# A change to a kernel

A Trainium2 kernel in raw Bass. Each change is traced through the code before it is run; then its result is given, and at the end why.

## The inputs

From the reference program:

~~~python
D_MODEL = 1024
BATCH = 1
SEQ = 512
DEPTH = 2
N_A = DEPTH // 2
N_B = DEPTH - N_A
POOL_WINDOWS = (2, 4, 8, 16)
POOL_GROUPS = len(POOL_WINDOWS)
GROUP_W = D_MODEL // POOL_GROUPS
MLA_HEADS = 8
QK_NOPE = 128
QK_ROPE = 64
V_HEAD = 128
Q_RANK = 768
KV_RANK = 256
ROPE_THETA = 10000.0
ATTN_SCALE = 1.0 / math.sqrt(QK_NOPE + QK_ROPE)
Q_BLOCK = 128
PEER_HEADS = 8
N_KEYS = 128
N_EXPERTS = N_KEYS * N_KEYS
PEER_TOPK = 16
PEER_DQ = 256
PEER_DHALF = PEER_DQ // 2
TOKEN_CHUNK = 128
PLE_DIM = 256
EPS = 1e-6
kernel_name = 'yoco_pool_mla_peer_ple_trunk'
_drawn_inputs = setup_inputs
def setup_inputs(seed: int = 0) -> dict:
    key = jax.random.key(seed)
    ks = jax.random.split(key, 24)
    f32 = jnp.float32
    def nrm(k, shape, fan_in):
        return jax.random.normal(k, shape, f32) * (fan_in ** -0.5)
    def gain(k, shape):
        return 1.0 + 0.02 * jax.random.normal(k, shape, f32)
    D = D_MODEL
    return {
        'x': jax.random.normal(ks[0], (BATCH, SEQ, D), f32),
        'p': jax.random.normal(ks[1], (DEPTH, BATCH, SEQ, PLE_DIM), f32),
        'positions': jax.random.randint(ks[2], (BATCH, 1), 0, 1024, jnp.int32) + jnp.arange(SEQ, dtype=jnp.int32)[None, :],
        'mix_norm': gain(ks[3], (DEPTH, D)),
        'ffn_norm': gain(ks[4], (DEPTH, D)),
        'pool_w': nrm(ks[5], (N_A, POOL_GROUPS, GROUP_W, GROUP_W), GROUP_W),
        'pool_scale': gain(ks[6], (N_A, D)),
        'kv_in_norm': gain(ks[7], (D,)),
        'w_dkv': nrm(ks[8], (D, KV_RANK + QK_ROPE), D),
        'kv_norm': gain(ks[9], (KV_RANK,)),
        'w_ukv': nrm(ks[10], (KV_RANK, MLA_HEADS * (QK_NOPE + V_HEAD)), KV_RANK),
        'w_dq': nrm(ks[11], (N_B, D, Q_RANK), D),
        'q_norm': gain(ks[12], (N_B, Q_RANK)),
        'w_uq': nrm(ks[13], (N_B, Q_RANK, MLA_HEADS * (QK_NOPE + QK_ROPE)), Q_RANK),
        'w_o': nrm(ks[14], (N_B, MLA_HEADS * V_HEAD, D), MLA_HEADS * V_HEAD),
        'peer_wq': nrm(ks[15], (DEPTH, D, PEER_HEADS * PEER_DQ), D),
        'peer_keys': nrm(ks[16], (DEPTH, PEER_HEADS, 2, N_KEYS, PEER_DHALF), PEER_DHALF),
        'peer_u': nrm(ks[17], (DEPTH, N_EXPERTS, D), D),
        'peer_v': nrm(ks[18], (DEPTH, N_EXPERTS, D), PEER_HEADS),
        'ple_norm': gain(ks[19], (DEPTH, D)),
        'ple_wg': nrm(ks[20], (DEPTH, D, D), D),
        'ple_wp': nrm(ks[21], (DEPTH, PLE_DIM, D), PLE_DIM),
        'final_norm': gain(ks[22], (D,)),
    }
def setup_inputs(seed=0):
    import zlib
    import numpy as np
    out = dict(_drawn_inputs(seed))
    spreads = {}
    factors = {'kv_in_norm': 8.0, 'kv_norm': 7.98, 'q_norm': 8.0, 'ple_norm': 7.437, 'final_norm': 2.819}
    for name, (base, spread) in spreads.items():
        noise = np.random.default_rng([zlib.crc32(name.encode()), seed]).standard_normal(out[name].shape)
        drawn = base * np.exp(spread * noise) if base else spread * noise
        out[name] = __import__('jax').numpy.asarray(drawn.astype(out[name].dtype))
    for name, factor in factors.items():
        out[name] = (out[name] * factor).astype(out[name].dtype)
    return out
~~~

## The kernel

This version passes the check below. Parts that the changes do not touch are left out, as marked.

~~~python
import numpy as np
import concourse.bass as bass
from concourse import mybir
from contextlib import ExitStack
F32 = mybir.dt.float32
BF16 = mybir.dt.bfloat16
I32 = mybir.dt.int32
U32 = mybir.dt.uint32
ALU = mybir.AluOpType
ACT = mybir.ActivationFunctionType
AX = mybir.AxisListType.X
P = 128
S, D, DEPTH = 512, 1024, 2
NC = S // P
DB = D // P
PAIRS = DEPTH * NC
WINDOWS = (2, 4, 8, 16)
GW = D // len(WINDOWS)
H, NOPE, ROPE, VH = 8, 128, 64, 128
# ... lines 20 to 26 left out
PLE = 256
# ... lines 28 to 30 left out
PIECE = 2048
GROUP = 2
SLOTS = 9
DIAGS = 7
GATHERS = PAIRS * KSEL
LATE = 12
# ... lines 37 to 42 stand in the diff
C_WIDTH = C_EPS + 1
FULL_ROWS, SHORT = 4, 4
FULL = FULL_ROWS * TOPK
CANDS = FULL + (TOPK - FULL_ROWS) * SHORT
G_KV, G_MIX1, G_PLE, G_CKV, G_Q = 0, DB, 2 * DB, 4 * DB, 4 * DB + KVR // P
# ... lines 48 to 66 left out
PLACED = [
    ((
        ("asks0", 0, 1, (0, 6, 8)), ("rank_b", 0, 1, (0, 3)), ("rank_c", 0, 1, (8, 11)),
        ("pool", 1, 1, (13, 14, 15, 18, 19)), ("fnorm", 1, 1, (21, 22, 24)),
        ("asks1", 0, 2, (25, 30, 36, 41, 50, 53)), ("rank_d", 0, 1, (46, 53)), ("rank_e", 0, 1, (63, 66)),
        ("pool", 2, 2, (61, 64, 64, 68, 71, 75, 78)), ("asks0", 1, 1, (81, 84, 86, 90, 94, 96)),
        ("rank0", 1, 1, (101, 114)),
    ),
# ... lines 75 to 88 stand in the diff
    ),
# ... lines 90 to 96 stand in the diff
    ),
# ... lines 98 to 104 stand in the diff
        ("uq", 6, 2, (119, 121, 123, 125, 127)),
    ),
# ... lines 107 to 113 stand in the diff
    ),
# ... lines 115 to 121 stand in the diff
    ),
# ... lines 123 to 129 stand in the diff
     "..............................................................DD"),
]
def in_order(stages):
# ... lines 133 to 141 left out
for _st in START:
    PARTS[_st] = PARTS.get(_st, 0) + STARTED[_st[0]]
SCHEDULE = in_order(START + [st[:3] for sts, _ in PLACED for st in sts] + END)
START_PARTS = [(st, part) for st in START for part in range(STARTED[st[0]])]
# ... lines 146 to 153 stand in the diff
        "dq": dict(normed=n, m_copied=1, b_copied=1, t_filled=n, t_copied=n),
        "uq": dict(m_copied=1, b_copied=1),
        "uqp": dict(m_copied=1, b_copied=1, t_filled=n, t_copied=n),
        "heads": dict(m_copied=2),
        "wo": dict(x_ready=n),
        "residual": dict(x_ready=1),
# ... lines 160 to 168 stand in the diff
def totals():
    count, at = {}, {}
    for st in SCHEDULE:
        at[st[:2]] = dict(count)
# ... lines 173 to 183 left out
def before(name, stage, g0):
    return AT[stage, g0].get(name, 0)
PIECES = {}
for _stage, _g, _n in SCHEDULE:
    for _w, _is in USES.get(_stage, []):
        for _i in _is:
            PIECES[_w, _g, _i] = len(PIECES)
FIRST_PIECES = sum(len(ids) for st in START for _, ids in USES.get(st[0], []))
# ... lines 192 to 199 stand in the diff
    for (name, g0, i), n in PIECES.items():
        kept = [groups for kept_name, groups in KEPT if name == kept_name and g0 in groups and i < 4]
        held = HELD.get((name, i), ((), None, None))
        if kept or g0 in held[0]:
# ... lines 204 to 210 stand in the diff
            found.append(("slot", FIRST_SLOT + n - 1, 0, None, False))
        else:
            r = len(ringed)
            found.append(("ring", r % RING, r // RING, ringed[r - RING] if r >= RING else None, False))
            ringed.append(n)
        if (name, g0) == ("wq", 2) and i < 4:
            last_wq = n
    return found
HOMES = homes()
def placed_parts(g):
    placed = [[] for _ in range(KSEL)]
    for name, g0, n, units in PLACED[g][0]:
# ... lines 223 to 262 left out
def run_between(stages, gather, close_pair=None):
    running, spread = {}, []
# ... lines 265 to 276 left out
        stage, g0, n = st
# ... lines 278 to 298 left out
def trunk(nc, consts, pools, gcols, gains, positions, x, pT, uv, near, far, weights, keys, out):
    ctx = ExitStack()
    with ctx:
        def sb(name, shape, dt=F32):
            return ctx.enter_context(nc.sbuf_tensor(name, shape, dt))
        def sem(name):
            return ctx.enter_context(nc.semaphore(name))
        W2 = GROUP * P
        X = sb("X", [P, NC, D])
        KV = sb("KV", [P, 2 * NC * D])
        KT = KV[:, 0:NC * D].rearrange("p (h s) -> p h s", h=H)
        V = KV[:, NC * D:2 * NC * D].rearrange("p (c d) -> p c d", c=NC)
# ... lines 311 to 321 stand in the diff
        TU = sb("TU", [P, DB, W2])
# ... lines 323 to 337 stand in the diff
        act_a = sb("act_a", [P, SLOTS])
        w = sb("w", [P, SLOTS])
        idx = sb("idx", [P, RANKED, KSEL], I32)
        gate = sb("gate", [P, RANKED, KSEL])
        top = sb("top", [P, GROUP, PH, 2, TOPK])
# ... lines 343 to 359 left out
        ident = cst[:, C_IDENT:C_IDENT + P]
# ... lines 361 to 366 left out
        acc = ps("acc", D)
        M = ps("M", D)
        T = ps("T", D)
        B = ps("B", D)
        MB = (M, B)
        blocks = "p (b t) -> p b t"
        sq_out = A[:, 1, D // 2:D].bitcast(BF16)
        HN = [SD[:, 0:D], SD[:, D:2 * D]]
        SDH = SD[:, :].rearrange("p (a d) -> p a d", a=2)
        scaled, TP = SDH[:, :, 0:D // 2], SDH[:, :, D // 2:D]
        asked = A[:, :, :].rearrange("p a (q t) -> p a q t", q=4)[:, :, 0:2, :]
        ckv = [SD[:, 320 * i:320 * i + KVR] for i in range(2)]
        kpe = [SD[:, 320 * i + KVR:320 * (i + 1)] for i in range(2)]
# ... lines 380 to 385 stand in the diff
        prob = SC[:, :].rearrange("p (k e s) -> p k e s", k=2, e=2)
        probT = SD[:, 0:D].rearrange("p (e s) -> p e s", e=2)
        adiag = SD[:, D:D + 2 * P].rearrange("p (e t) -> p e t", e=2)
# ... lines 389 to 395 stand in the diff
        half_pooled, half_ready = sem("half_pooled"), sem("half_ready")
# ... lines 397 to 407 stand in the diff
        t_filled = sem("t_filled")
        t_copied, m_copied, b_copied = sem("t_copied"), sem("m_copied"), sem("b_copied")
        squared, mixed, pooled = sem("squared"), sem("mixed"), sem("pooled")
        att_scored, att_maxed, att_exped = sem("att_scored"), sem("att_maxed"), sem("att_exped")
        att_normed, att_turned, att_copied, att_out = (sem("att_normed"), sem("att_turned"),
                                                       sem("att_copied"), sem("att_out"))
        gate_shifted, gate_exped = sem("gate_shifted"), sem("gate_exped")
        idx_ready, gate_ready = sem("idx_ready"), sem("gate_ready")
        rows_loaded = [sem(f"rows_loaded{i}") for i in range(SLOTS)]
        dotted_or_added, gelued, weighted = sem("dotted_or_added"), sem("gelued"), sem("weighted")
        diag_ready, pe_added = sem("diag_ready"), sem("pe_added")
        out_ready, out_stored = sem("out_ready"), sem("out_stored")
        dve_steps = sem("dve_steps")
        half_summed, hat_scaled, half_gated, half_added = (sem("half_summed"), sem("hat_scaled"), sem("half_gated"),
                                                           sem("half_added"))
        out_squared, out_biased, out_rooted = sem("out_squared"), sem("out_biased"), sem("out_rooted")
        trig_shifted, trig_done = sem("trig_shifted"), sem("trig_done")
# ... lines 425 to 427 left out
        late_loaded = [sem(f"late_loaded{i}") for i in range(LATE)]
# ... lines 429 to 431 left out
        def used(name, g0, i):
            return PIECES[name, g0, i] + 1
        def norm_number(stage, g0, i=0):
            return before("normed", stage, g0) + i
        block = ctx.enter_context(nc.Block())
        @block.sync
        def _(sp):
            sp.dma_start(X[:, 0, :], x[0:P, :]).then_inc(x_loaded[0], 16)
# ... lines 440 to 451 stand in the diff
                if had is not None and not there:
                    sp.wait_ge(weights_used, had + 1)
                if where == "KV" and not there and i == 0 and g0:
                    free_at = ("fnorm", NC + 2) if name == "ple_wg" else ("asks0", g0)
                    sp.wait_ge(x_ready, before("x_ready", *free_at))
                if not there:
                    src = weights[name, g0 // NC][i]
                    if where == "KT":
                        place_of, src = places[where][h], src.rearrange("p (k c) -> p k c", k=DB)
# ... lines 461 to 485 stand in the diff
        def _(pool):
            nc.gpsimd.memset(diag[0][:], 0.0).then_inc(zeros_ready, 1)
            nc.gpsimd.memset(rooted[:, :], 1.0).then_inc(one_ready, 1)
            for g in range(PAIRS):
                for k in range(KSEL):
# ... lines 491 to 493 left out
                    if n < SLOTS:
                        if s >= FIRST_SLOT:
                            pool.wait_ge(weights_used, s - FIRST_SLOT + 2)
# ... lines 497 to 505 left out
            pool.wait_ge(weights_used, used("ple_wp", PAIRS - 2, 0))
# ... lines 507 to 514 left out
        def _(pe):
            def piece(name, g0, i):
                where, h, loads, _, _ = HOMES[PIECES[name, g0, i]]
                pe.wait_ge(w_loaded[where][h], 16 * (loads + 1))
# ... lines 519 to 530 left out
            def products(g0, n, name, pieces, lhsT, kb, cols, at=lambda i: i * 256):
                for i in pieces:
                    wp = piece(name, g0, i)
                    for ch in range(n):
                        if ch:
                            yield STEP
                        last = product(MB[ch][:, at(i):at(i) + cols], lhsT, ch, wp, kb, cols)
                    last.then_inc(weights_used, 1)
            def wait_mb(stage, g0, n=2):
# ... lines 540 to 564 stand in the diff
                    g = g0 + i
                    pe.wait_ge(mixed, g + 1)
                    pe.wait_ge(later_pools_loaded if g else pools_loaded, 16)
                    if g:
                        pe.wait_ge(t_copied, before("t_copied", "pool", g0) + i)
                    for b in range(DB):
                        wnd = b // 2
                        dst = T[:, b * P:(b + 1) * P]
# ... lines 573 to 577 left out
                    last.then_inc(t_filled, 1)
# ... lines 579 to 581 left out
                    pe.wait_ge(t_copied, before("t_copied", "pool", g0) + i + 1)
                    if i:
                        pe.wait_ge(x_ready, before("x_ready", "pool", g0) + i)
# ... lines 585 to 594 left out
                            last.then_inc(half_pooled, 1)
                    last.then_inc(pooled if i < n - 1 else weights_used, 1)
            def fnorm_stage(g0, n):
# ... lines 598 to 610 stand in the diff
                    pe.wait_ge(t_copied, before("t_copied", "fnorm", g0) + i)
                    transposes(HN[i], DB).then_inc(t_filled, 1)
            def asks_stage(half, g0, n):
                stage, width = f"asks{half}", n * P
                lo = place_of(g0) * P
                if (half, g0) == (0, 1):
                    pe.wait_ge(x_ready, before("x_ready", stage, g0))
                def queries(p):
                    dst, name = ((B, "b_copied"), (M, "m_copied"))[p % 2]
                    if before(name, stage, g0) + p // 2:
                        pe.wait_ge((b_copied, m_copied)[p % 2], before(name, stage, g0) + p // 2)
                    if p == 0:
                        pe.wait_ge(t_copied, before("t_copied", stage, g0))
# ... lines 624 to 631 left out
                    last.then_inc(weights_used, 1)
                def scores(p):
# ... lines 634 to 636 left out
                    pe.wait_ge((b_copied, m_copied)[p % 2], before(name, stage, g0) + p // 2 + 1)
                    if p >= 2:
                        pe.wait_ge(t_copied, before("t_copied", stage, g0) + p - 1)
                    for i in range(n):
                        for e in range(2):
                            at = (p % 2) * 512 + (2 * i + e) * P
                            last = nc.tensor.matmul(T[:, at:at + P], asked[:, p % 2, e, i * P:(i + 1) * P],
                                                    keysT[:, 8 * half + 2 * p + e, :], start=True, stop=True)
                    last.then_inc(t_filled, 1)
# ... lines 646 to 706 left out
            def uq_stage(g0, n):
                pe.wait_ge(t_copied, before("t_copied", "uq", g0))
                wait_mb("uq", g0)
                for q in range(4):
                    wp = piece("w_uq_nope", g0, q)
                    for e in range(2):
                        if e:
                            yield STEP
                        at = (2 * (q % 2) + e) * W2
# ... lines 716 to 731 left out
            def heads_stage(g, n):
# ... lines 733 to 736 left out
                def score(k):
# ... lines 738 to 742 left out
                    for e in range(2):
                        dst, h = B[:, e * 512:e * 512 + width], 2 * k + e
# ... lines 745 to 804 left out
            def wp_stage(g0, n):
                pe.wait_ge(b_copied, before("b_copied", "wp", g0))
# ... lines 807 to 814 left out
            def tail_stage(g0, n):
                t0 = before("t_copied", "tail", g0)
                pe.wait_ge(t_copied, t0)
                for half in range(2):
                    pe.wait_ge(half_summed, half + 1)
                    transposes(X[:, g0 % NC, half * 512:half * 512 + 512], 4, at=half * 512).then_inc(t_filled, 1)
                    if half == 0:
                        warm(5, M, ident)
                    pe.wait_ge(t_copied, t0 + half + 1)
                    for i in (half, half + 2):
                        half_product(0, i, piece("ple_wg", g0, i)).then_inc(weights_used, 1)
                yield
            def add_stage(g0, n):
# ... lines 828 to 830 left out
                for i in range(n):
                    if i:
                        yield STEP
                    for half in range(2):
                        last = product(MB[i][:, half * 512:half * 512 + 512], pt, i,
                                       wp[:, half * 1024:half * 1024 + 1024], 2, 512)
                last.then_inc(weights_used, 1)
                yield
            stages = dict(pool=pool_stage, fnorm=fnorm_stage, asks0=lambda g, n: asks_stage(0, g, n),
# ... lines 840 to 846 stand in the diff
                g, k = divmod(n, KSEL)
                mine = [m for m in range(g * KSEL, (g + 1) * KSEL) if not on_dve(m)]
                if n == mine[0] and g:
                    pe.wait_ge(x_ready, before("x_ready", "residual", g - 1) + 1)
# ... lines 851 to 859 left out
                if n == GATHERS - WARM_LAST:
                    wait_mb("tail", PAIRS - 1, 1)
# ... lines 862 to 865 left out
        def _(act):
            def norms(stage, g0, srcs, width, i=0):
# ... lines 868 to 874 left out
                if n == 0:
                    act.wait_ge(cst_loaded, 16)
                act.wait_ge(squared, n + len(srcs))
                nc.scalar.activation(rms[:, n:n + len(srcs)], ss[:, n:n + len(srcs)], ACT.Sqrt, bias=eps,
                                     scale=1.0 / width).then_inc(normed, len(srcs))
            def rows(g0, n):
                return [X[:, (g0 + i) % NC, :] for i in range(n)]
            def pool_stage(g0, n):
                for i in range(n):
                    act.wait_ge(x_loaded[g0 + i], 16)
                yield from norms("pool", g0, rows(g0, n), D)
# ... lines 886 to 893 stand in the diff
                yield
                if g0 == 0:
                    return
                for i in range(n):
                    yield
                    act.wait_ge(t_filled, before("t_filled", "fnorm", g0) + i + 1)
                    lo = place_of(g0 + i) * P
                    nc.scalar.activation(TT[:, :, lo:lo + P], T[:, :].rearrange(blocks, t=P), ACT.Copy
                                         ).then_inc(t_copied, 1)
            def asks_stage(half, g0, n):
                stage = f"asks{half}"
                for p in range(4):
                    yield
                    act.wait_ge(weights_used, used("wq", g0, 4 * half + p))
                    if p >= 2:
                        act.wait_ge(t_filled, before("t_filled", stage, g0) + p - 1)
                    nc.scalar.activation(asked[:, p % 2, :, 0:n * P],
                                         (B, M)[p % 2][:, :].rearrange("p (e t) -> p e t", e=2)[:, :, 0:n * P],
                                         ACT.Copy).then_inc((b_copied, m_copied)[p % 2], 1)
# ... lines 913 to 916 left out
            def rank_stage(name, g, n):
# ... lines 918 to 921 left out
                if g == 0:
                    r = norm_number("fnorm", 0)
                    act.wait_ge(hp_ready, 1)
# ... lines 925 to 928 left out
            def latent_stage(g0, n):
                act.wait_ge(x_ready, before("x_ready", "latent", g0))
# ... lines 931 to 933 left out
                act.wait_ge(weights_used, used("w_dkv", g0, 0))
# ... lines 935 to 966 left out
            def heads_stage(g, n):
# ... lines 968 to 970 left out
                at = (g % GROUP) * P
# ... lines 972 to 1018 left out
            def tail_stage(g0, n):
# ... lines 1020 to 1024 left out
                for half in range(2):
                    at = slice(half * 512, half * 512 + 512)
# ... lines 1027 to 1042 left out
            stages = dict(pool=pool_stage, fnorm=fnorm_stage, asks0=lambda g, n: asks_stage(0, g, n),
                          asks1=lambda g, n: asks_stage(1, g, n), trig=trig_stage,
# ... lines 1045 to 1051 left out
                          gain=gain_stage)
            def gather(n):
# ... lines 1054 to 1062 left out
                if not on_dve(n):
                    if adds_on_pe(n) == DIAGS:
                        act.wait_ge(pe_warmed, 1)
                    act.wait_ge(weighted, n + 1)
                    if not slot_frees_diag(n) and adds_on_pe(n) > DIAGS:
# ... lines 1068 to 1073 stand in the diff
            act.wait_ge(out_stored, 16 * (NC + 1))
        @block.vector
        def _(dve):
# ... lines 1077 to 1082 left out
            def reciprocal_rms(stage, g0, i=0):
                n = norm_number(stage, g0, i)
                dve.wait_ge(normed, n + 1)
# ... lines 1086 to 1090 left out
            def pool_stage(g0, n):
                def mix(i):
                    g = g0 + i
                    r = reciprocal_rms("pool", g0, i)
                    if g >= 2:
                        dve.wait_ge(t_filled, before("t_filled", "pool", g0) + i)
                    nc.vector.tensor_scalar(hpool[:, g % 2, :], X[:, g, :], r, None, ALU.mult).then_inc(mixed, 1)
                def turned(i):
                    if g0 + i == 0:
                        dve.wait_ge(cols_loaded, 16)
                    dve.wait_ge(t_filled, before("t_filled", "pool", g0) + i + 1)
                    nc.vector.tensor_tensor(
                        TP.rearrange("p a (b t) -> p a b t", t=P), T[:, :].rearrange("p (a b t) -> p a b t", a=2, t=P),
                        gc[:, G_MIX0:G_MIX0 + DB].rearrange("p (a b) -> p a b", a=2).unsqueeze(3)
                        .broadcast_to([P, 2, DB // 2, P]), ALU.mult).then_inc(t_copied, 1)
                def product_done(i):
                    if i < n - 1:
                        dve.wait_ge(pooled, before("pooled", "pool", g0) + i + 1)
# ... lines 1109 to 1115 stand in the diff
                            product_done(0)
                        else:
                            dve.wait_ge(half_pooled, 1)
                        step(nc.vector.tensor_tensor(scaled[:, half, :], M[:, at], pool_scale[:, at], ALU.mult))
                        settle()
                        nc.vector.tensor_tensor(X[:, 0, at], X[:, 0, at], scaled[:, half, :], ALU.add
                                                ).then_inc((half_ready, x_ready)[half], 1)
                def add(i):
# ... lines 1124 to 1130 left out
                    nc.vector.tensor_tensor(Xg, Xg, scaled, ALU.add).then_inc(x_ready, 1)
# ... lines 1132 to 1146 left out
            def fnorm_stage(g0, n):
                yield
                if g0 == 0:
                    for half in range(2):
                        dve.wait_ge(t_filled, before("t_filled", "fnorm", 0) + half + 1)
# ... lines 1152 to 1172 stand in the diff
            def top16(values, left, tops, places):
                step(nc.vector.max(tops[:, 0:8], values))
                settle()
# ... lines 1176 to 1181 left out
            def asks_stage(half, g0, n):
                stage, first = f"asks{half}", place_of(g0)
                yield
                for p in range(4):
                    yield
                    dve.wait_ge(t_filled, before("t_filled", stage, g0) + p + 1)
# ... lines 1188 to 1196 left out
                    found.then_inc(t_copied, 1)
            def rank_stage(name, g, n):
# ... lines 1199 to 1202 left out
                dve.wait_ge(t_copied, before("t_copied", *asks) + h0 % 4 + nh)
# ... lines 1204 to 1270 left out
            def trig_stage(g, n):
# ... lines 1272 to 1282 left out
                for i, ahead in ((0, 0.25), (1, 0.0)):
                    dst = cs[:, i, :, :].rearrange("p c d -> p (c d)")
# ... lines 1285 to 1323 left out
            def latent_stage(g0, n):
# ... lines 1325 to 1331 left out
                for i in range(n):
                    yield
                    dve.wait_ge(t_filled, t0 + i + 1)
                    at = slice(i * P, (i + 1) * P)
# ... lines 1336 to 1510 left out
            stages = dict(pool=pool_stage, fnorm=fnorm_stage, asks0=lambda g, n: asks_stage(0, g, n),
                          asks1=lambda g, n: asks_stage(1, g, n), trig=trig_stage,
# ... lines 1513 to 1518 left out
                          residual=residual_stage, enorm=enorm_stage, add=add_stage, tail=tail_stage,
                          renorm=renorm_stage)
# ... lines 1521 to 1548 left out
            dve.wait_ge(cst_loaded, 16)
# ... lines 1550 to 1576 left out
def kernel(x, p, positions, mix_norm, ffn_norm, pool_w, pool_scale, kv_in_norm, w_dkv, kv_norm, w_ukv,
# ... lines 1578 to 1580 left out
    (x, p, positions, mix_norm, ffn_norm, pool_w, pool_scale, kv_in_norm, w_dkv, kv_norm, w_ukv, w_dq, q_norm, w_uq,
     w_o, peer_wq, peer_keys, peer_u, peer_v, ple_norm, ple_wg, ple_wp, final_norm) = (
        np.asarray(v) for v in (
            x, p, positions, mix_norm, ffn_norm, pool_w, pool_scale, kv_in_norm, w_dkv, kv_norm, w_ukv, w_dq, q_norm,
            w_uq, w_o, peer_wq, peer_keys, peer_u, peer_v, ple_norm, ple_wg, ple_wp, final_norm))
    consts, pools = shape_constants()
    arrays = {
        "consts": consts,
# ... lines 1589 to 1595 stand in the diff
    }
    for l in range(DEPTH):
        arrays[f"uv{l}"] = np.concatenate([peer_u[l], peer_v[l]], axis=1)
# ... lines 1599 to 1631 left out
~~~

## The check

Each version is built for the chip and then run in the instruction-level simulator with its race detector on. The run must end, and the outputs must be finite and agree with the reference within bounds. A version can fail by a data race, a semaphore race, a deadlock, NaN or inf, wrong values, a read of memory that it has not written, or a refusal by the build. The simulator fills memory that was never written with NaN and refuses most reads of bytes that still belong to an earlier tile.

## Change 1, to the kernel above

~~~diff
--- before.py
+++ after.py
@@ -37,6 +37,7 @@
 NEAR = 3 * D // 2
 RANKED = 2
 DESCRIPTORS = 2048
+ROWS = 64
 WARM, WARM_AGAIN, WARM_LAST = 11, 3, 5
 STEP = "step"
 C_IDENT, C_MASK, C_IOTA, C_INV, C_EPS = 0, P, 2 * P, 2 * P + TOPK, 2 * P + TOPK + HALF
@@ -75,14 +76,14 @@
      "..........D....D.D....D.D.D.D.DD.DD....D..............D........D"
      "...D.D.D.D.D.....DDD.DD....DD.....D..D.....D..D..D..D..D..D..D.D"),
     ((
-        ("renorm", 1, 1, (0, 0)), ("residual", 0, 1, (2, 3)), ("rank1", 1, 1, (5, 10)), ("fnorm", 2, 2, (13, 16, 19, 21)),
+        ("renorm", 1, 1, (0, 0, 1)), ("residual", 0, 1, (2, 3)), ("rank1", 1, 1, (5, 10)), ("fnorm", 2, 2, (13, 16, 19, 21)),
         ("asks0", 2, 2, (21, 26, 33, 39, 49, 54)), ("rank0", 2, 1, (61, 71)),
         ("asks1", 2, 2, (65, 70, 76, 83, 89, 98)), ("rank1", 2, 1, (103, 114)), ("trig", 0, 1, (110, 117)),
     ),
      "DDD..........D...D....DDD..D.DDD......D.....D............D.....D"
      "....D.D.....DD.....D.....DD....D...................D...........D"),
     ((
-        ("renorm", 2, 1, (0, 0)), ("residual", 1, 1, (2, 3)), ("enorm", 0, 2, (4, 6, 8, 10)),
+        ("renorm", 2, 1, (0, 0, 1)), ("residual", 1, 1, (2, 3)), ("enorm", 0, 2, (4, 6, 8, 10)),
         ("gates", 0, 2, (12, 17, 24, 26, 32)), ("rank0", 3, 1, (16, 45)), ("add", 0, 2, (35, 40, 43, 43)),
         ("latent", 4, 2, (44, 45, 47, 54, 62, 62, 63)), ("keys", 4, 2, (63, 70, 75)),
         ("dq", 4, 2, (76, 78, 83, 88, 89, 91, 93)), ("rank1", 3, 1, (73, 99)), ("uq", 4, 2, (94, 98, 104, 105, 109)),
@@ -90,7 +91,7 @@
      "DDD....D...D...D...D...D..DD...D.....D....D..........D......D..D"
      "..D..D..D..D..D..D..D..D..D..D.D..D....D..DD..D...D.D..D..D....D"),
     ((
-        ("renorm", 3, 1, (0, 0)), ("residual", 2, 1, (2, 2)), ("uqp", 4, 2, (2, 2, 3, 5, 7, 8)), ("gain", 4, 1, (8, 10)),
+        ("renorm", 3, 1, (0, 0, 1)), ("residual", 2, 1, (2, 2)), ("uqp", 4, 2, (2, 2, 3, 5, 7, 8)),
         ("heads", 4, 1, (8, 10, 12, 15, 19, 21, 23, 25)), ("heads", 5, 1, (25, 26, 29, 32, 35, 37, 39, 40)),
         ("wo", 4, 2, (42, 46, 50, 54, 58)), ("fnorm", 4, 2, (59, 61, 63, 63)),
         ("asks0", 4, 2, (63, 67, 73, 78, 84, 92)), ("rank0", 4, 1, (101, 110)),
@@ -98,7 +99,7 @@
      "DDD...D..D....DD.....D..D..D..D..D.DD..D..D..D..D..D..D..D..D.DD"
      "...D..D..D..D..D..D..D..D..D..D..D........D..D..D..D..D.DDD....D"),
     ((
-        ("renorm", 4, 1, (0, 0)), ("residual", 3, 1, (2, 2)), ("asks1", 4, 2, (4, 7, 10, 17, 24, 29)),
+        ("renorm", 4, 1, (0, 0, 1)), ("residual", 3, 1, (2, 2)), ("asks1", 4, 2, (4, 7, 10, 17, 24, 29)),
         ("rank1", 4, 1, (34, 49)), ("enorm", 2, 2, (38, 40, 42, 43)), ("gates", 2, 2, (44, 53, 56, 58, 66)),
         ("rank0", 5, 1, (59, 82)), ("add", 2, 2, (66, 70, 74, 74)), ("latent", 6, 2, (74, 76, 77, 80, 87, 90, 91)),
         ("keys", 6, 2, (91, 95, 102)), ("rank1", 5, 1, (95, 111)), ("dq", 6, 2, (103, 104, 106, 114, 114, 116, 117)),
@@ -107,7 +108,7 @@
      "DDDDDDDDD...D..D..D......................D..DD......DDDDDDDD...."
      "..DD....D...D.D..........D.D.DD......D.D.D.DD......D..DDDDDDDD.D"),
     ((
-        ("renorm", 5, 1, (0, 0)), ("residual", 4, 1, (2, 2)), ("uqp", 6, 2, (2, 2, 5, 6, 8, 9)),
+        ("renorm", 5, 1, (0, 0, 1)), ("residual", 4, 1, (2, 2)), ("uqp", 6, 2, (2, 2, 5, 6, 8, 9)),
         ("heads", 6, 1, (9, 13, 14, 19, 23, 27, 30, 32)), ("heads", 7, 1, (32, 34, 37, 42, 46, 50, 53, 55)),
         ("wo", 6, 2, (56, 60, 64, 65, 70)), ("fnorm", 6, 2, (71, 73, 75, 76)),
         ("asks0", 6, 2, (76, 80, 86, 91, 96, 103)), ("rank0", 6, 1, (109, 116)),
@@ -115,7 +116,7 @@
      "DDD...D..D..D..D...D..DD...DD..D....D.D.DD..D..D...D..D..DD.D..D"
      "...D..D..D..D......DD.D..D.D..D....D....D....D.....D..D..D...D.D"),
     ((
-        ("renorm", 6, 1, (0, 0)), ("residual", 5, 1, (2, 2)), ("asks1", 6, 2, (3, 3, 6, 13, 20, 25)),
+        ("renorm", 6, 1, (0, 0, 1)), ("residual", 5, 1, (2, 2)), ("asks1", 6, 2, (3, 3, 6, 13, 20, 25)),
         ("gain", 7, 1, (30, 33)),
         ("rank1", 6, 1, (33, 50)), ("enorm", 4, 2, (38, 40, 42, 43)), ("gates", 4, 2, (43, 52, 56, 60, 72)),
         ("rank0", 7, 1, (65, 88)), ("add", 4, 2, (72, 77, 82, 86)), ("rank1", 7, 1, (94, 104)),
@@ -123,7 +124,7 @@
      "DDDDDDD.DD....DD.....D...................D.D...D.....D.D.DDDDD.."
      "........DD.D....................................D...D..........."),
     ((
-        ("renorm", 7, 1, (0, 0)), ("residual", 6, 1, (2, 3)), ("enorm", 6, 1, (3, 6, 9)), ("gates", 6, 1, (10, 12, 14, 16, 19)),
+        ("renorm", 7, 1, (0, 0, 1)), ("residual", 6, 1, (2, 3)), ("enorm", 6, 1, (3, 6, 9)), ("gates", 6, 1, (10, 12, 14, 16, 19)),
         ("add", 6, 1, (19, 23, 26, 28)), ("wp", 7, 1, (30, 32)),
     ),
      "DDD.D.DDDD.DD.D.DDD.....DD......................................"
@@ -146,8 +147,8 @@
 def incs(stage, g0, n):
     second = 1 if n == 2 else 0
     return {
-        "pool": dict(normed=n, t_filled=n, t_copied=n, x_ready=n, pooled=n - 1),
-        "fnorm": dict(normed=n, hp_ready=n, t_filled=n if g0 else 2, t_copied=n if g0 else 2),
+        "pool": dict(normed=n, t_filled=n, t_copied=n, x_ready=n, pooled=n - 1, b_copied=0 if g0 else 1),
+        "fnorm": dict(normed=n, hp_ready=n, t_filled=n if g0 else 2, t_copied=n if g0 else 2, gain_spread=1),
         **{name: dict(idx_ready=1) for name in RANKS},
         "latent": dict(normed=2 * n, hat_ready=n, t_filled=n + 1, t_copied=n + 1, m_copied=1, b_copied=1),
         "keys": dict(m_copied=2, b_copied=2),
@@ -160,9 +161,9 @@
         "enorm": dict(normed=n, hat_ready=n, t_filled=n, t_copied=n),
         "gates": dict(m_copied=1, b_copied=second),
         "add": dict(m_copied=1, b_copied=second, x_ready=n, normed=n if g0 >= NC else 0),
-        "renorm": dict(hp_ready=1),
+        "renorm": dict(hp_ready=1, gain_spread=1),
         "tail": dict(normed=1, t_filled=2, t_copied=2),
-        "gain": dict(m_copied=1),
+        "gain": dict(m_copied=1, gain_spread=1),
         "asks0": dict(b_copied=2, m_copied=2, t_filled=4, t_copied=4),
         "asks1": dict(b_copied=2, m_copied=2, t_filled=4, t_copied=4),
     }.get(stage, {})
@@ -192,8 +193,8 @@
 FIRST_SLOT = SLOTS - FIRST_PIECES + 1
 POOL_HOME = 3
 KEPT = [("pool_w", (0, 1, 2)), ("wq", (1, 2)), ("ple_wg", (4, 6, 7))]
-HELD = {("ple_wg", 1): ((0, 2), "KV", 3), ("w_dkv", 0): ((4, 6), "KT", 0), ("w_dkv", 1): ((4, 6), "small", 0),
-        ("wq", 4): ((0, 2), "extra", 0), ("wq", 5): ((0, 2), "extra", 1),
+HELD = {("ple_wg", 1): ((0, 2), "KV", 3), ("w_dkv", 0): ((4, 6), "KT", 0),
+        ("wq", 4): ((0, 2), "extra", 0), ("wq", 6): ((0, 2), "extra", 2), ("ple_wg", 3): ((0, 2), "extra", 2), ("wq", 5): ((0, 2), "extra", 1),
         ("ple_wg", 0): ((0, 2), "extra", 0), ("ple_wg", 2): ((0, 2), "extra", 1), ("ple_wp", 0): ((4, 6), "extra", 0)}
 def homes():
     found, ringed, loads, last_wq, last_in = [], [], {}, 0, {}
@@ -204,7 +205,7 @@
             where, home = held[1:] if g0 in held[0] else ("KV", POOL_HOME if name == "pool_w" else i)
             first = (held[0] if g0 in held[0] else kept[0])[0]
             loads[where, home] = loads.get((where, home), 0) + (g0 == first)
-            had = last_in.get((where, home)) if where in ("extra", "small") else last_wq if g0 in held[0] else None
+            had = last_in.get((where, home)) if where == "extra" else last_wq if g0 in held[0] else None
             found.append((where, home, loads[where, home] - 1, had, g0 != first))
             last_in[where, home] = n
         elif n < FIRST_PIECES:
@@ -311,11 +312,12 @@
         poolm = KV[:, 0:12 * P].rearrange("p (k w t) -> p k w t", k=3, w=4)
         pool_scale = KV[:, 12 * P:12 * P + D]
         hpool = KV[:, 12 * P + D:12 * P + 3 * D].rearrange("p (i d) -> p i d", i=2)
-        KPE = sb("KPE", [ROPE, S])
+        low_high = sb("KPE", [P, S])
+        KPE = low_high[0:ROPE, :]
+        rows_of_gains = low_high[ROWS:ROWS + 8, :]
         cs = sb("cs", [P, 2, NC, HALF])
         cst = sb("cst", [P, C_WIDTH])
         gc = sb("gc", [P, G_WIDTH])
-        gain = sb("gain", [P, D])
         HP = sb("HP", [P, D])
         A = sb("A", [P, 2, D])
         TT = sb("TT", [P, DB, W2])
@@ -323,15 +325,13 @@
         SC = sb("SC", [P, PIECE])
         SD = sb("SD", [P, PIECE])
         ring = [sb(f"w{i}", [P, PIECE]) for i in range(RING)]
-        extra = [sb(f"extra{i}", [P, PIECE]) for i in range(2)]
-        small = [sb("small", [P, DB * ROPE])]
+        extra = [sb(f"extra{i}", [P, PIECE]) for i in range(3)]
         final_gain = extra[1][:, 0:D]
-        pt = sb("pt", [P, PLE // P, W2])
         ss = sb("ss", [P, TOTAL["normed"]])
         rms = sb("rms", [P, TOTAL["normed"]])
         rstd = sb("rstd", [P, TOTAL["normed"]])
         slot = [sb(f"slot{i}", [P, 2 * D]) for i in range(SLOTS)]
-        places = {"ring": ring, "slot": slot, "extra": extra, "small": small, "KV": [KV[:, i * PIECE:(i + 1) * PIECE] for i in range(4)],
+        places = {"ring": ring, "slot": slot, "extra": extra, "KV": [KV[:, i * PIECE:(i + 1) * PIECE] for i in range(4)],
                   "KT": [KT[:, :, 2 * P:4 * P]]}
         diag = [sb(f"diag{i}", [P, P]) for i in range(DIAGS)]
         a = sb("a", [P, SLOTS])
@@ -380,6 +380,7 @@
         ckvT = SD[:, 640:640 + 2 * W2].rearrange(blocks, b=2)
         qpe = [SD[:, 512 * i:512 * (i + 1)] for i in range(2)]
         rtmp = SD[:, 1536:2048]
+        pt = SD[:, 1536:2048].rearrange(blocks, b=PLE // P)
         QT = TU
         QPT = A[0:ROPE, :, :].rearrange("p a (b t) -> p (a b) t", t=W2)
         keysT = TU[:, :, :].rearrange("p k (a t) -> p (k a) t", t=P)
@@ -389,7 +390,8 @@
         wanted = half_f[:, :, KSEL // 2:KSEL].bitcast(U32)
         apart = SC[:, :].bitcast(U32)
         outs = [TU[:, 4 * i:4 * i + 4, :].rearrange("p b t -> p (b t)") for i in range(2)] + [SD[:, 0:D], SD[:, D:2 * D]]
-        cst_loaded, cols_loaded, scale_loaded = sem("cst_loaded"), sem("cols_loaded"), sem("scale_loaded")
+        cst_loaded, cols_loaded = sem("cst_loaded"), sem("cols_loaded")
+        rows_of_gains_loaded, scale_spread = sem("rows_of_gains_loaded"), sem("scale_spread")
         pools_loaded, positions_loaded, one_ready = sem("pools_loaded"), sem("positions_loaded"), sem("one_ready")
         zeros_ready, pe_warmed = sem("zeros_ready"), sem("pe_warmed")
         later_pools_loaded = sem("later_pools_loaded")
@@ -397,11 +399,11 @@
         x_loaded = [sem(f"x_loaded{c}") for c in range(NC)]
         w_loaded = {"ring": [sem(f"ring_loaded{i}") for i in range(RING)],
                     "KV": [sem(f"kept_loaded{i}") for i in range(4)], "KT": [sem("held_loaded")],
-                    "extra": [sem(f"extra_loaded{i}") for i in range(2)], "small": [sem("small_loaded")],
+                    "extra": [sem(f"extra_loaded{i}") for i in range(3)],
                     "slot": [sem(f"slot_loaded{i}") for i in range(SLOTS)]}
         keys_loaded = sem("keys_loaded")
         pt_loaded = sem("pt_loaded")
-        gain_loaded, gain_spread = sem("gain_loaded"), sem("gain_spread")
+        gain_spread = sem("gain_spread")
         weights_used, last_embedded = sem("weights_used"), sem("last_embedded")
         normed = sem("normed")
         hat_ready, hp_ready, x_ready = sem("hat_ready"), sem("hp_ready"), sem("x_ready")
@@ -440,12 +442,16 @@
             sp.dma_start(cst[:], consts).then_inc(cst_loaded, 16)
             sp.dma_start(KV[:, 0:4 * P], pools[:, 0:4 * P]).then_inc(pools_loaded, 16)
             sp.dma_start(gc[:], gcols).then_inc(cols_loaded, 16)
+            sp.dma_start(rows_of_gains, gains).then_inc(rows_of_gains_loaded, 16)
             groups = 0
             for (name, g0, i), n in PIECES.items():
                 if name == "ple_wp":
                     width, c = GROUP * P, g0 % NC
                     if groups:
                         sp.wait_ge(weights_used, last_wp)
+                    if g0 < PAIRS - GROUP:
+                        normed_by = "fnorm", g0 + GROUP
+                        sp.wait_ge(t_filled, before("t_filled", *normed_by) + GROUP)
                     sp.dma_start(pt[:, :, 0:width], pT[g0 // NC, :, :, c * P:c * P + width]).then_inc(pt_loaded, 16)
                     groups, last_wp = groups + 1, n + 1
                 where, h, loads, had, there = HOMES[n]
@@ -461,25 +467,15 @@
                     else:
                         place_of = places[where][h][:, 0:src.shape[1]]
                     sp.dma_start(place_of, src).then_inc(w_loaded[where][h], 16)
-                if n == 0:
-                    sp.dma_start(pool_scale, gains[0:1, :].broadcast_to([P, D])).then_inc(scale_loaded, 16)
                 if name == "wq" and i == (1 if g0 else 0) and g0 in KEY_GROUPS:
                     if g0:
                         sp.wait_ge(x_ready, before("x_ready", "fnorm", g0))
                     sp.dma_start(TU[:, :, :], keys[g0 // NC]).then_inc(keys_loaded, 16)
-                    if g0 == 0:
-                        sp.dma_start(gain[:], gains[1:2, :].broadcast_to([P, D])).then_inc(gain_loaded, 16)
                 if n == FIRST_PIECES - 1:
                     sp.dma_start(KV[:, 4 * P:12 * P], pools[:, 4 * P:12 * P]).then_inc(later_pools_loaded, 16)
                     sp.dma_start(pos_i[:], positions).then_inc(positions_loaded, 16)
                     for c in range(1, NC):
                         sp.dma_start(X[:, c, :], x[c * P:(c + 1) * P, :]).then_inc(x_loaded[c], 16)
-                if (name, g0, i) == ("w_uq_pe", NC, 1):
-                    sp.wait_ge(hp_ready, before("hp_ready", "renorm", NC - 1) + 1)
-                    sp.dma_start(gain[0:1, :], gains[2:3, :]).then_inc(gain_loaded, 16)
-                if (name, g0, i) == ("wq", PAIRS - 2, 7):
-                    sp.wait_ge(weights_used, used("ple_wg", 2, 2))
-                    sp.dma_start(final_gain[0:1, :], gains[3:4, :]).then_inc(gain_loaded, 16)
             sp.wait_ge(out_ready, NC + 1)
             sp.dma_start(out[(NC - 1) * P:NC * P, D // 2:D], outs[NC - 1][:, D // 2:D]).then_inc(out_stored, 16)
         @block.gpsimd
@@ -540,25 +536,35 @@
                 for ch, name in list(enumerate(("m_copied", "b_copied")))[:n]:
                     if before(name, stage, g0):
                         pe.wait_ge(copied[ch], before(name, stage, g0))
-            def warm(times, dst=acc, by=diag[0][:]):
+            def warm(times, dst=M, by=diag[0][:]):
                 for _ in range(times):
                     last = nc.tensor.matmul(dst[:, 0:P], by, by, start=True, stop=True)
                 return last
             def spread(dst, row):
-                one = ident[0:1, 0:1].broadcast_to([1, P])
                 for half in range(2):
-                    last = nc.tensor.matmul(dst[:, half * 512:half * 512 + 512], one,
-                                            row[0:1, half * 512:half * 512 + 512], start=True, stop=True)
+                    at = ROWS + 2 * row + half
+                    last = nc.tensor.matmul(dst[:, half * 512:half * 512 + 512],
+                                            ident[ROWS:ROWS + 8, at:at + 1].broadcast_to([8, P]), rows_of_gains,
+                                            start=True, stop=True)
                 return last
             def gain_stage(g, n):
                 pe.wait_ge(m_copied, before("m_copied", "gain", g))
-                pe.wait_ge(gain_loaded, 32 if g == NC else 48)
-                spread(M, gain if g == NC else final_gain).then_inc(gain_spread, 1)
-                yield
+                spread(M, 3).then_inc(gain_spread, 1)
+                yield
+            def renorm_stage(g, n):
+                pe.wait_ge(t_copied, before("t_copied", "renorm", g))
+                spread(T, 1 + g // NC).then_inc(gain_spread, 1)
+                yield
+                yield
+                pe.wait_ge(hp_ready, before("hp_ready", "renorm", g) + 1)
             def pool_stage(g0, n):
                 if g0 == 0:
                     pe.wait_ge(zeros_ready, 1)
                     warm(WARM)
+                    pe.wait_ge(cst_loaded, 16)
+                    pe.wait_ge(rows_of_gains_loaded, 16)
+                    spread(B, 0).then_inc(scale_spread, 1)
+                    spread(acc, 1).then_inc(gain_spread, 1)
                 yield
                 for i in range(n):
                     yield
@@ -598,13 +604,15 @@
                 if g0 == 0:
                     yield
                     pe.wait_ge(t_copied, before("t_copied", "fnorm", 0))
-                    pe.wait_ge(cst_loaded, 16)
+                    pe.wait_ge(b_copied, before("b_copied", "fnorm", 0))
                     for half in range(2):
                         pe.wait_ge((half_ready, x_ready)[half], 1)
                         transposes(X[:, 0, half * 512:half * 512 + 512], 4, at=half * 512).then_inc(t_filled, 1)
-                        last = warm((3, 2)[half])
+                        last = warm((3, 2)[half], B)
                     last.then_inc(pe_warmed, 1)
                     return
+                wait_mb("fnorm", g0, 1)
+                spread(M, 1 + g0 // NC).then_inc(gain_spread, 1)
                 for i in range(n):
                     yield
                     pe.wait_ge(hp_ready, before("hp_ready", "fnorm", g0) + i + 1)
@@ -840,7 +848,7 @@
                           asks1=lambda g, n: asks_stage(1, g, n), latent=latent_stage, keys=keys_stage,
                           dq=dq_stage, uq=uq_stage, uqp=uqp_stage, heads=heads_stage, wo=wo_stage,
                           enorm=enorm_stage, gates=gates_stage, add=add_stage, wp=wp_stage, tail=tail_stage,
-                          gain=gain_stage)
+                          gain=gain_stage, renorm=renorm_stage)
             def gather(n):
                 if on_dve(n):
                     return
@@ -886,8 +894,9 @@
                 yield
             def gain_stage(g, n):
                 yield
-                act.wait_ge(gain_spread, 1 if g == NC else 2)
-                nc.scalar.activation(gain[:] if g == NC else final_gain, M[:, :], ACT.Copy).then_inc(m_copied, 1)
+                act.wait_ge(gain_spread, before("gain_spread", "gain", g) + 1)
+                act.wait_ge(weights_used, used("ple_wg", 2, 2))
+                nc.scalar.activation(final_gain, M[:, :], ACT.Copy).then_inc(m_copied, 1)
             def fnorm_stage(g0, n):
                 act.wait_ge(x_ready, before("x_ready", "fnorm", g0))
                 yield from norms("fnorm", g0, rows(g0, n), D)
@@ -1068,6 +1077,8 @@
                         act.wait_ge(pe_added, adds_on_pe(n) - DIAGS)
                     nc.scalar.activation(diag[adds_on_pe(n) % DIAGS][:], ident, ACT.Copy, scale=weight_of(n)
                                          ).then_inc(diag_ready, 1)
+            act.wait_ge(scale_spread, 1)
+            nc.scalar.activation(pool_scale, B[:, :], ACT.Copy).then_inc(b_copied, 1)
             act.wait_ge(one_ready, 1)
             nc.scalar.activation(rooted[:, :], rooted[:, :], ACT.Sqrt)
             run_between(stages, gather)
@@ -1109,7 +1120,7 @@
                     else:
                         dve.wait_ge(weights_used, used("pool_w", g0, 0))
                 def add_first():
-                    dve.wait_ge(scale_loaded, 16)
+                    dve.wait_ge(b_copied, 1)
                     for half in range(2):
                         at = slice(half * 512, half * 512 + 512)
                         if half:
@@ -1152,21 +1163,21 @@
                         nc.vector.tensor_tensor(TT[:, 4 * half:4 * half + 4, 0:P],
                                                 T[:, half * 512:half * 512 + 512].rearrange(blocks, t=P),
                                                 columns(G_FFN0 + 4 * half, 4), ALU.mult).then_inc(t_copied, 1)
-                    dve.wait_ge(gain_loaded, 16)
                 for i in range(n):
                     if i:
                         yield
                     g = g0 + i
                     r = reciprocal_rms("fnorm", g0, i)
-                    if g == NC:
-                        dve.wait_ge(m_copied, before("m_copied", "gain", NC) + 1)
-                    nc.vector.scalar_tensor_tensor(HN[i] if g else HP[:, :], X[:, g % NC, :], r, gain[:, :],
+                    if i == 0:
+                        dve.wait_ge(gain_spread, before("gain_spread", "fnorm", g) + 1)
+                    nc.vector.scalar_tensor_tensor(HN[i] if g else HP[:, :], X[:, g % NC, :], r, (M if g else acc)[:, :],
                                                    ALU.mult, ALU.mult).then_inc(hp_ready, 1)
             def renorm_stage(g, n):
                 g0 = asked_in(0, g)
                 m = norm_number("fnorm", g0, g - g0)
                 dve.wait_ge(dotted_or_added, DOTS[g * KSEL - 1])
-                nc.vector.scalar_tensor_tensor(HP[:, :], X[:, g % NC, :], rstd[:, m:m + 1], gain[:, :],
+                dve.wait_ge(gain_spread, before("gain_spread", "renorm", g) + 1)
+                nc.vector.scalar_tensor_tensor(HP[:, :], X[:, g % NC, :], rstd[:, m:m + 1], T[:, :],
                                                ALU.mult, ALU.mult).then_inc(hp_ready, 1)
                 yield
                 dve.wait_ge(hp_ready, before("hp_ready", "renorm", g) + 1)
@@ -1589,7 +1600,7 @@
         "pools": pools,
         "gcols": np.concatenate([v.reshape(-1, P).T for v in (kv_in_norm, mix_norm[1], ple_norm[0], ple_norm[1],
                                                               kv_norm, q_norm[0], mix_norm[0], ffn_norm[0])], axis=1),
-        "gains": np.stack([pool_scale[0], ffn_norm[0], ffn_norm[1], final_norm]),
+        "gains": np.stack([pool_scale[0], ffn_norm[0], ffn_norm[1], final_norm]).reshape(8, D // 2),
         "positions": positions.reshape(NC, P).T,
         "x": x.reshape(S, D),
         "pT": p.reshape(DEPTH, S, PLE // P, P).transpose(0, 3, 2, 1),
~~~

### Trace

1. Diff, in order.
 - `ROWS = 64`.
 - `renorm` gets units `(0, 0, 1)`; `gain 4` is dropped.
 - `incs`: pool 0 counts one `b_copied`; `gain_spread` is counted in fnorm, renorm and gain.
 - `HELD`: `w_dkv 1` leaves `small`; `wq 6` and `ple_wg 3` go to `extra[2]`.
 - The `KPE` buffer grows to 128 partitions, with gain rows on 64..71. `gain`, `small` and `pt` are removed; `extra` becomes three; `pt` becomes `SD[:, 1536:2048]`.
 - Sync: one `rows_of_gains` DMA replaces four gain DMAs; the `pt` load gains a `t_filled` wait.
 - PE: `spread` reads the gain rows and fills B, acc, M or T; warms move to M and B; a `renorm` stage is new.
 - ACT copies B to `pool_scale`; the final gain waits on `weights_used`.
 - DVE reads gains from acc, M or T.
 - Host: `gains` becomes `[8, 512]`.

2. Space. Removed per partition: `gain` 4096, `small` 2048, `pt` 2*256*4 = 2048. Added: one `extra`, 8192. `KPE` already took S*4 bytes per partition. The net is zero.

3. Does `spread` compute the broadcast? For row 3, half 1, `at` = 64+6+1 = 71. `ident[64:72, 71:72]` has its single one on partition 71, which holds flat row 7 of `gains`, the second half of `final_norm`. The output is [128, 512] in one bank and both operands start at partition 64. All eight rows are loaded before the first product through `rows_of_gains_loaded`, and `cst_loaded` covers `ident`. No zero meets an unwritten NaN.

4. Start. PE warms M, spreads row 0 to B (`scale_spread` 1) and row 1 to acc (`gain_spread` 1). ACT waits `scale_spread` 1, copies B, and increments `b_copied` to 1 ahead of every other ACT copy. DVE's `dve.wait_ge(b_copied, 1)` can be met only by that. The later warm into B follows `pe.wait_ge(b_copied, before("b_copied", "fnorm", 0))`, which is 1. The opening spreads need neither ACT nor DVE to move first, so no cycle appears.

5. acc. DVE reads acc while writing HP for pair 0, after `gain_spread` 1: `before` is 0, and fnorm 0 is counted once though the pool stage makes the increment. Could the first gather overwrite acc early? Its diagonal is made by ACT after `act.wait_ge(weighted, n + 1)`; a weight needs a dot, and a dot needs HP. The order holds through that chain.

6. `extra[2]`. `wq 6` at g0=0 is load 0 and at g0=2 is already there. `ple_wg 3` at g0=0 is load 1 with `had` the g0=2 use of `wq 6`, since `asks1 2` stands before `gates 0`; at g0=2 it is there again. For g0=4 the piece is kept in KV as before. `w_dkv 1` is 512 wide and fits a ring slot; its consumer lines are left out.

7. `pt` in SD. For g0=0 the load waits until both fnorm 2 transposes have read HN, so HN[1] at 1024..2047 is free. Add 0 reads `pt` at units 35..43 and latent 4, whose `rtmp` shares the bytes, begins at 44. For g0=2 it waits for fnorm 4, after heads 4 and 5; for g0=4, fnorm 6, after heads 7. For g0=6 there is no later HN writer and `last_wp` orders add 4's read. `outs[3]` covers the same bytes, but the last output needs tail products that follow wp 7 on PE, whose matmuls complete in order. Does enorm write SD? Its body is left out. Latent uses the same `hat_ready` with `ckv` in SD, which suggests, without proving, that the hats live elsewhere.

8. Can the new `t_filled` wait block the sync queue for ever? fnorm 2 stands in list entry 1 and add 0 in entry 2; fnorm 4 before add 2; fnorm 6 before add 4. No weight needed by the awaited fnorm lies behind the wait.

9. Renorm in T. PE waits for all earlier `t_copied`, spreads row 1 + g//4, and at unit 1 waits for this renorm's `hp_ready` before later T writers. The next PE stage begins at unit 2 or after. DVE reads one PSUM operand, legal for `scalar_tensor_tensor`. A cycle would need PE to be held, before renorm, by a gather of the old pair whose dot DVE issues only after renorm. Entry 6 ends in eleven PE gathers, so this matters at renorm 7. The DVE gather and `close_pair` bodies are left out; printed lines do not show a weight postponed past renorm.

10. fnorm in M. `wait_mb("fnorm", g0, 1)` waits only for `m_copied`. Do all earlier M readers count there? Pool does not: `add_first` reads M and signals `x_ready`, and asks0 1 has an explicit `x_ready` wait after pool 2. For fnorm 1, at unit 21 after pool 1 ended at 19, PE gathers 19 and 20 lie between (both dots in the string). Gather 20 needs DVE's dot, issued after the pool part, so DVE's in-order queue orders the read, provided the dot is not issued ahead.

11. wo likewise counts only `x_ready`. fnorm 4 starts at 59, after wo's last unit 58, which is a PE gather. fnorm 6 starts at 71 after unit 70, which is `D`, so PE's last gather is 69. If DVE reads M in its unit 70 part and weight 69 was issued earlier, nothing printed orders that read before `spread(M, 2)`. If weights trail dots by one unit, or M was read by the earlier parts, the order holds. The wo body and DVE gather are left out, so this stays an open possibility of a race on M.

12. After fnorm's spread, both DVE reads of M finish before PE's `hp_ready` waits pass, so later asks writes to M are safe. The final gain waits for `ple_wg 2` of group 2, the last tenant of `extra[1]`, and then increments `m_copied`.

13. Weighing: arithmetic, counts, space and the `pt` move close. The riskiest access is the fnorm spread into M after wo or pool, released through `x_ready` while PE waits only on `m_copied`; the printed closing is `act.wait_ge(weighted, n + 1)`, which ties PE gathers to the weights, and a weight needs DVE's dot. It is weakest at fnorm 6. A renorm deadlock ranks behind. A pass is slightly favoured, with a data race as the main alternative.

Verdict before the run: it passes the check (chance of passing: 57 in 100).

### Result

The version failed with a data race.

~~~text
PsumBankConflict: PSUM bank conflict (core 0): DVE READ(M) and the earlier PE WRITE(M) both use PSUM bank 2, partitions 0-31, and nothing orders them: the earlier instruction is PE instruction #2624 and engine DVE is only synchronized with PE instructions through #2617.
Prior Instruction I-7851 :  PE Matmult wait:S[m_copied]>=38 out=[dt.float32@M_set:[[1024, 128], [1, 512]]] in=[dt.float32@KPE_set+32768:[[512, 8], [1, 512]], dt.float32@cst_set+19588:[[305, 8], [0, 128]]] start_tensor_calc=True stop_tensor_calc=True tile_size=(32, 128) tile_position=(64, 0) 
Current Instruction I-19456 : DVE TensorTensor wait:S[weights_used]>=75 out=[dt.float32@X_set+2048:[[4096, 128], [1, 1024]]] in=[dt.float32@X_set+2048:[[4096, 128], [1, 1024]], dt.float32@M_set:[[1024, 128], [1, 1024]]] op=AluOpType.add  update:S[x_ready]++1
~~~

## Trying a fix

Step 11 found this. PE #2624 is the `spread` into `M` for fnorm 6, waiting only for `m_copied` 38. DVE's I-19456 is wo 6's add from `M` into chunk 2, after `weights_used` 75, and signals `x_ready`. PE must wait for that count.

~~~diff
--- before.py
+++ after.py
@@ -613,4 +613,5 @@
                     return
                 wait_mb("fnorm", g0, 1)
+                pe.wait_ge(x_ready, before("x_ready", "fnorm", g0))
                 spread(M, 1 + g0 // NC).then_inc(gain_spread, 1)
                 for i in range(n):
~~~

The new wait holds `spread` until every earlier pool or wo addition has signalled `x_ready`, so DVE has finished reading `M`; fnorm 1, 2 and 4 are covered too. ACT already waits for the same count in this stage, and DVE reaches those additions before its fnorm part, so a deadlock is unlikely. Counts and space do not change. What remains is a later fault that the run had not reached, at renorm 6 or 7, the final gain or the last `pt` load. Chance of passing: 80 in 100.

The patched version passed the check.

The run confirms that one direct wait removes the race and that no deadlock or later fault follows in the simulator; the patched version was not run on a chip. It cures the fault. The try named wo 6 flatly, though that body is left out. The count takes in both additions of the stage, so the overlap of `spread` with the second one is given up.

## Why change 1 failed

Deciding rule, from the code and the message: a new PSUM write must be ordered after every other engine's earlier reads of the same bank and quadrant, most directly by each reader's own signal. The table counts `"wo": dict(x_ready=n)` and no copy, so a wait on copies says nothing of that reader.

A chip is exposed too. The Trainium skill's PSUM page says that a TensorE write and a VectorE read of one bank and quadrant at the same time collide, and that the reader mostly gets wrong data; an early spread would also replace the product by gains.

Before the change, PE's fnorm wrote only T, and acc in fnorm 0's warms. After wo, later M writers followed its `hp_ready` wait.

The trace in hindsight. Step 11 reached the exact place: "nothing printed orders that read before `spread(M, 2)`". Step 13 then leaned on `act.wait_ge(weighted, n + 1)` as closing the access and forecast a pass, although step 11 had left that link open.

ACT's own fnorm begins with an `x_ready` wait, while PE's had none for g0 above 0. That contrast, with no printed wait against the race, pointed to a failure. Assuming that weight 69 follows DVE's read of M was the unchecked step.

Step 10 accepts the same indirect ordering for fnorm 1; the repair adds a direct wait there as well. Step 9's renorm deadlock did not appear in the patched version, which keeps that renorm code.

To carry over. When a change gives a stage a new write into a shared PSUM bank, list every earlier reader of the bank and check that the write is ordered after each read, by a wait on that reader's own semaphore or by a chain of waits that can be shown whole; here wo's read signalled `x_ready`, not `m_copied`, and the chain through the gathers had an open link.
